# A change to a kernel

A Trainium2 kernel in raw Bass. Each change is traced through the code before it is run; then its result is given, and at the end why.

## The inputs

From the reference program:

~~~python
D_MODEL = 2048
BATCH = 1
SEQ = 256
DEPTH = 2
GRID_W = 64
CTX_LEN = 256
HD = 64
H_A = 8
D_A = H_A * HD
H_B = 12
HKV_B = 4
D_B = H_B * HD
KV_B = HKV_B * HD
H_C = 6
NOPE_C = 128
ROPE_DIM = 64
QK_C = NOPE_C + ROPE_DIM
V_C = 128
D_C = H_C * V_C
Q_LORA = 768
KV_LORA = 512
D_MIX = D_A + D_B + D_C
N_IN = 3 * D_A + D_B + 2 * KV_B + Q_LORA + KV_LORA + ROPE_DIM + D_MIX
NA_ROWS = 8
NA_COLS = 16
SW_WINDOW = 128
SW_BLOCK = 128
Q_BLOCK = 128
ROPE_BASE = 10000.0
ADA_SCALE = 0.5
EPS = 1e-6
NEG_INF = -1e30
DEPTH_2 = 1
N_META = 16
POOL_WIDTH = D_MODEL
POOL_WINDOWS = (2, 4, 8, 16)
N_POOL_GROUPS = len(POOL_WINDOWS)
POOL_GROUP = POOL_WIDTH // N_POOL_GROUPS
CONV_WIDTH = D_MODEL
CONV_K = 3
N_BRANCHES = 2
FFN_HIDDEN = ((8 * D_MODEL // 3 + 255) // 256) * 256
IN_PROJ_WIDTH = POOL_WIDTH + 3 * CONV_WIDTH + N_BRANCHES * D_MODEL
_drawn_inputs = setup_inputs
def setup_inputs(seed=0):
    out = dict(first_inputs(seed))
    for name, value in second_inputs(seed + 1).items():
        if name != "x":
            out[name + "_2"] = value
    return out
def setup_inputs(seed=0):
    import zlib
    import numpy as np
    out = dict(_drawn_inputs(seed))
    spreads = {}
    factors = {'norm_w': 8.0,
     'b_ada': 8.0,
     'qn_a': 8.0,
     'kn_a': 8.0,
     'rpb_a': 8.0,
     'qn_b': 8.0,
     'kn_b': 8.0,
     'sink_b': 8.0,
     'qa_norm': 8.0,
     'kva_norm': 8.0,
     'w_qb': 3.327,
     'qn_c': 8.0,
     'kn_c': 8.0,
     'norm_mix_g_2': 2.993,
     'b_gate_2': 8.0,
     'pool_scale_2': 47.021,
     'norm_ffn_g_2': 20.173,
     'norm_final_g_2': 7.772}
    for name, (base, spread) in spreads.items():
        noise = np.random.default_rng([zlib.crc32(name.encode()), seed]).standard_normal(out[name].shape)
        drawn = base * np.exp(spread * noise) if base else spread * noise
        out[name] = __import__('jax').numpy.asarray(drawn.astype(out[name].dtype))
    for name, factor in factors.items():
        out[name] = (out[name] * factor).astype(out[name].dtype)
    return out
~~~

## The kernel

This version passes the check below. Parts that the changes do not touch are left out, as marked.

~~~python
import concourse.bass as bass
import numpy as np
from concourse import mybir
F32 = mybir.dt.float32
F32R = mybir.dt.float32r
ALU = mybir.AluOpType
ACT = mybir.ActivationFunctionType
AXX = mybir.AxisListType.X
P = 128
D = 2048
DT = D // P
L = 256
DEPTH = 2
HD = 64
H_A, H_B, H_C = 8, 12, 6
NOPE, ROPE = 128, 64
QK_C = NOPE + ROPE
Q_LORA, KV_LORA = 768, 512
GRID_W, NA_COLS, NA_ROWS = 64, 16, 8
# ... lines 20 to 27 left out
WINDOWS = (2, 4, 8, 16)
# ... lines 29 to 50 left out
    at, out = 0, {}
# ... lines 52 to 63 left out
class Sig:
    known = False
    def __init__(self, nc, name, step=1):
        self.sem, self.step, self.n, self.table = nc.alloc_semaphore(name), step, 0, {}
    def up(self, *keys):
        self.n += self.step
        for k in keys:
            self.table[k if isinstance(k, tuple) else (k,)] = self.n
        return self.sem, self.step
    def at(self, *key):
        return self.sem, self.table[key] if Sig.known else 0
    def last(self):
        return self.sem, self.n
class Quiet:
    def then_inc(self, sem, step):
        return self
    def wait_ge(self, sem, n):
        return self
# ... lines 82 to 86 left out
    def __init__(self, kind, layer, index, kt, width, cols, n, x, pieces, source, ready=None):
        self.kind, self.layer, self.index, self.kt, self.width, self.cols = kind, layer, index, kt, width, cols
# ... lines 89 to 91 left out
        self.base = self.before = self.after = self.id = None
X_KINDS = ("ckv", "cq0", "cq1", "kvb", "qb", "ka", "qa", "va", "wqb", "wkvb")
def cols_of(a, n, step=HD):
# ... lines 95 to 107 left out
    for kind, cols, tt in (("ckv", cols_of(ckv, 512), tk), ("cq0", cols_of(cq, 512), tq),
                           ("cq1", cols_of(cq + 512, 256) + hb[8:], tq),
                           ("kvb", cols_of(kb, 256) + cols_of(vb, 256), tk), ("qb", hb[:8], tq),
                           ("ka", cols_of(ka, 512), tk), ("qa", cols_of(qa, 512), tq),
                           ("va", cols_of(va, 512), tk)):
# ... lines 113 to 153 left out
        self.kind, self.tile = UNITS[unit]
        self.layer, self.s, self.unit, self.stream, self.qt = layer, s, unit, stream, qt
# ... lines 156 to 166 left out
class Plan:
# ... lines 168 to 170 left out
        self.queue, self.at, self.left = [], 0, {}
        self.homes, self.before, self.more = [], [], []
# ... lines 173 to 190 left out
    def chunks(self, groups, made_before=0):
# ... lines 192 to 195 left out
        for g, after in zip(groups, groups[1:] + [None]):
# ... lines 197 to 199 left out
            made = made_before if g is groups[0] else 0
            for c in range(g.nch):
                if g.ready in ("h", "hn_mix", "hn_ffn", "cq", "y"):
# ... lines 203 to 205 left out
                    made = max(made, upto)
# ... lines 207 to 228 left out
        turn, last = list(range(RAW)), {}
# ... lines 230 to 349 left out
def build(nc, d):
    pl = make_plan()
    S = {}
    def sig(name, step=1):
        S[name] = Sig(nc, name, step)
# ... lines 355 to 357 left out
    a_ev, v_ev, p_ev, e_ev = sig("a_ev"), sig("v_ev"), sig("p_ev"), sig("e_ev")
    scored, turned, valued = sig("scored"), sig("turned"), sig("valued")
    maxed, normed, v_copied, a_copied, exped = (sig(n) for n in ("maxed", "normed", "v_copied", "a_copied", "exped"))
# ... lines 361 to 373 left out
        at = place[0]
# ... lines 375 to 379 left out
    def own(name, shape, dt=F32):
# ... lines 381 to 389 left out
    ssq = own("ssq", [P, 8, 8])
    rq = own("rq", [P, 4, 4])
    sk = own("sk", [P, 4])
    rope = own("rope", [P, 4, 2, 2 * HD])
# ... lines 394 to 399 left out
    TB = 2048
    place[0] += (ONE_AT - place[0]) % 256
    block = region(16 * TB * 2 + 256 + 32 * TB + 1024 + 12 * TB)
    HB = 16 * TB
# ... lines 404 to 407 left out
    bias = [sb(f"bias{t}", [P, 9, 256], F32, block + HB + 3 * TB + t * 9 * 1024) for t in range(2)]
# ... lines 409 to 414 left out
    VC = sb("vc", [P, 4, 768], F32, block + 6 * TB)
    KP = sb("kp", [P, 4, HD], F32, t_at + 32 * TB)
    s_at = t_at + 32 * TB + 1024
    SC = sb("scr", [P, 12, 512], F32, s_at)
# ... lines 419 to 445 left out
    PS = nc.alloc_psum_tensor("ps", [P, 8, 512], F32)
    def C(name, rows=P):
        a, b = CONST[name]
        return const[0:rows, a:b]
# ... lines 450 to 510 left out
    def arow_of(g):
        return SC[:, 11, :] if g < ADA_FIRST or g == ADA_BETWEEN else HF[:, 15, :]
    ada_opens = {8: 0, 21: 1}
    keys_last = [next(g for g in pl.groups if g.kind == "wkvb" and g.layer == l and g.index == 2) for l in range(DEPTH)]
    def ada_bank(g):
        return 6 + g % 2 if g < ADA_FIRST else 4 if g == ADA_BETWEEN else 7
    drains = {"z": "a", "kpe": "a", "ckv": "av", "cq0": "av", "cq1": "av", "kvb": "av", "qb": "av", "ka": "av",
              "qa": "av", "va": "a", "wqb": "av", "wkvb": "av", "wout": "v", "u": "a", "gc": "a", "ya": "v", "v": "v",
              "gb": "v", "ga": "a", "gbr": "a", "mix": "v", "wo": "v", "ffn": "av", "down": "v"}
    def norm_tiles(l):
        return {"qa": (T_QA, wq[:, 4 * l:4 * l + 1]), "ka": (T_KA, Pm("kn_a", l)),
                "qb": (T_QB, wq[:, 4 * l + 1:4 * l + 2]), "cq1": (T_QB + 4, wq[:, 4 * l + 1:4 * l + 2]),
# ... lines 523 to 528 stand in the diff
        if tag == 0:
            return SC[:, 5, :], [SC[:, 6, :], SC[:, 7, :]], 512, 3, DT - 4
        if tag == 1:
            return T[:, 0, :], [T[:, 2, :], T[:, 3, :]], N2, 3, DT - 4
        if tag == "wo":
            return T2[:, 0, 0:N2], [T2[:, 2, 0:N2], T2[:, 3, 0:N2]], L, 3, DT - 4
        return T4[:, 0, :], [T4[:, 2, :], T4[:, 3, :]], L, 3, DT - 4
    def square_source(tag, k):
        if tag == "x" or tag == 0:
            return T[:, k, :]
# ... lines 539 to 541 left out
    def sync_engine(SP):
        SP.dma_start(param[:, :], d["param"]).then_inc(*param_in.up("in"))
        for n, what in enumerate(pl.loads):
            h = pl.homes[n]
            if pl.before[n] is not None:
# ... lines 547 to 549 left out
                else:
                    SP.wait_ge(*lo.at(was[0].id, was[1]))
            elif h >= RAW:
                SP.wait_ge(*used.at("done", keys_last[(h - RAW) // RAW_ATT].id))
# ... lines 554 to 563 left out
    def tensor_engine(PE):
# ... lines 565 to 580 left out
        def ada_turn(g):
# ... lines 582 to 585 left out
            mm.then_inc(*e_ev.up(("ada", g)))
        def mean(tag, buf, first, last, *keys):
# ... lines 588 to 591 left out
            mm.then_inc(*e_ev.up(*keys))
# ... lines 593 to 616 left out
        def banks_left(g):
            for e in drains[g.kind]:
                PE.wait_ge(*{"a": a_ev, "v": v_ev, "p": p_ev}[e].at("free", g.id))
# ... lines 620 to 627 left out
        def chunk(g, c):
            m = g.m0 + c
            s = m % RING
            PE.wait_ge(*lo.at(g.id, c))
# ... lines 632 to 636 left out
            for j, k in enumerate(ks):
# ... lines 638 to 642 left out
                if g.kind in X_KINDS:
                    wh, wl = whi[:, s, w0:w0 + g.width], wlo[:, s, w0:w0 + g.width]
                    for t in range(g.n // P):
                        o = PS[:, g.base + t, 0:g.width]
# ... lines 647 to 650 left out
                else:
                    for t in range(g.width // P):
                        o = PS[:, g.base + t, 0:g.n]
                        w = slice(w0 + t * P, w0 + t * P + P)
                        if g.kind == "kpe":
                            PE.matmul(o, whi[:, s, w], xh, start=k == 0, stop=False)
                            mm = PE.matmul(o, whi[:, s, w], xl, start=False, stop=k == g.kt - 1)
                            continue
# ... lines 659 to 661 left out
            mm.then_inc(*used.up((g.id, c), *([("done", g.id)] if c == g.nch - 1 else [])))
        def evac(g, p):
            l = g.layer
            if g.kind == "kpe":
                if p == 0:
                    PE.wait_ge(*a_ev.at("kpt", l))
                    for t in range(4):
                        mm = PE.matmul(PS[:, g.base, t * P:t * P + HD], SC[:, 7, t * P:(t + 1) * P], C("fold"), start=True,
                                       stop=True)
                    mm.then_inc(*e_ev.up(("kpt", l)))
            elif g.kind in X_KINDS and g.kind != "va":
# ... lines 673 to 680 stand in the diff
                if g.kind == "wkvb":
                    PE.wait_ge(*p_ev.at("roped", *key))
                b = g.base + t
                if g.kind in ("wqb", "wkvb"):
                    step = QK_C if g.kind == "wqb" else P
                    for h in range(2):
                        PE.transpose(PS[:, b, h * P:h * P + P], q[:, step * h:step * h + P], ident)
                    mm = PE.transpose(PS[:, b, 2 * P:3 * P], r[:, 0:P], ident)
                else:
                    for i in range(2 if g.kind == "kvb" else 4):
                        mm = PE.transpose(PS[:, b, i * P:i * P + P], q[:, i * P:i * P + P], ident)
                mm.then_inc(*e_ev.up(("pb", *key)))
            elif g.kind in ("wout", "wo", "down"):
# ... lines 694 to 696 left out
                if k == npool:
                    PE.wait_ge(*p_ev.at("sq", tag, npool - 1))
                    PE.wait_ge(*v_ev.at("free", before_last(g).id))
                    mean(tag, acc, True, False, ("msq", tag, -1))
                if k >= npool:
                    PE.wait_ge(*a_ev.at("sq", tag, k))
                    mean(tag, bufs[k % 2], False, k == DT - 1, ("msq", tag, k))
        def before_last(g):
            return pl.groups[g.id - 1]
# ... lines 706 to 803 left out
    O_BANK = 6
# ... lines 805 to 820 left out
    def scalar_engine(AC):
# ... lines 822 to 838 left out
        def square(tag, k):
            acc, bufs, n, _, npool = squares_of(tag)
            src = square_source(tag, k)
# ... lines 842 to 850 left out
        def root(tag):
# ... lines 852 to 855 left out
            if rest:
                ins = AC.activation(ssq[0:rest, 0, full:full + 1], PS[0:rest, bank, full:full + 1], ACT.Sqrt,
                                    bias=C("eps", rest))
# ... lines 859 to 876 left out
        def evac(g, p):
# ... lines 878 to 901 left out
            elif g.kind == "u":
# ... lines 903 to 907 left out
                AC.activation(T2[:, 4 * (p % 2), 16 + N2 - g.n:16 + N2], PS[:, g.base + p, 0:g.n], ACT.Copy).then_inc(
                    *a_ev.up(("u", k), *([("free", gid)] if p == 3 else [])))
                AC.wait_ge(*v_ev.at("pool_sum", k))
                AC.activation(PH[:, k, 0:L], T2[:, 4 * (p % 2) + 3, 0:L], ACT.Copy).then_inc(*a_ev.up(("pooled", k)))
# ... lines 912 to 917 left out
            elif g.kind == "gb":
                k = 4 * g.index + p
                AC.wait_ge(*v_ev.at("conv_y", k))
                AC.activation(CHI[:, k, 0:L], T3[:, p % 2, 0:L], ACT.Copy).then_inc(*a_ev.up(("conv", k)))
            elif g.kind == "ga":
# ... lines 923 to 925 left out
                AC.activation(T3[:, 2 + p % 2, 0:L], PS[:, g.base + p, 0:L], ACT.Sigmoid,
                              bias=Pm("b_gate", k)).then_inc(
                    *a_ev.up(("ga", k), *([("free", gid)] if p == 3 else [])))
            elif g.kind == "gbr":
                if g.index:
                    AC.wait_ge(*v_ev.at("mix_read", g.index - 1))
                for m in range(4):
                    ins = AC.activation(G4[:, m, 0:L], PS[:, g.base + m, 0:L], ACT.Sigmoid,
                                        bias=Pm("b_gate", DT + 4 * g.index + m))
                ins.then_inc(*a_ev.up(("gbr", g.index), ("free", gid)))
            elif g.kind == "mix":
                k = 4 * g.index + p
                AC.wait_ge(*v_ev.at("mix_y", k))
                AC.activation(PH[:, k, 0:L], T3[:, p % 2, 0:L], ACT.Copy).then_inc(*a_ev.up(("mixed", k)))
            elif g.kind == "ffn":
# ... lines 941 to 945 left out
                AC.activation(T3[:, 2 + p, 0:L], PS[:, g.base + p, 0:L], ACT.Silu).then_inc(
                    *a_ev.up(("silu", f), *([("free", gid)] if p == 1 else [])))
                AC.wait_ge(*v_ev.at("ffn_y", f))
                AC.activation(FH[:, f, 0:L], T3[:, p, 0:L], ACT.Copy).then_inc(*a_ev.up(("ffn", f)))
        def kpe(g, p):
            l = g.layer
            if p == 0:
                AC.activation(SC[:, 7, :], PS[:, g.base, :], ACT.Copy).then_inc(*a_ev.up(("kpt", l)))
                AC.wait_ge(*e_ev.at("kpt", l))
            t = p
            AC.activation(SC[:, 5, t * HD:(t + 1) * HD], PS[:, g.base, t * P:t * P + HD], ACT.Copy).then_inc(
                *a_ev.up(("kp", l, t)))
            AC.activation(SC[:, 5, 256 + t * HD:256 + (t + 1) * HD], PS[:, g.base, t * P:t * P + HD], ACT.Square,
                          accum_out=sk[:, t:t + 1]).then_inc(
                *a_ev.up(("sk", l, t), *([("free", g.id)] if t == 3 else [])))
# ... lines 961 to 967 stand in the diff
                src = PS[:, g.base + t, :]
                if t % 2 in squared:
                    AC.wait_ge(*a_ev.at("read", *squared[t % 2]))
                squared[t % 2] = key
                if g.kind in ("ckv", "cq0"):
                    j = 2 if g.kind == "ckv" else 0
                    AC.activation(sq, src, ACT.Square, accum_out=rq[:, t, j:j + 1]).then_inc(*a_ev.up(("read", *key)))
                elif g.kind == "cq1":
                    AC.activation(sq[:, 0:256], src[:, 0:256], ACT.Square, accum_out=rq[:, t, 1:2])
                    AC.activation(sq[:, 256:512], src[:, 256:512], ACT.Square).then_inc(
                        *a_ev.up(("sqh", *key), ("read", *key)))
# ... lines 979 to 1002 stand in the diff
                key = (g.id, t)
                b = PS[:, g.base + t, :]
                tok = slice(P * t, P * t + P)
                lat = t < 2
                free = [("free", g.id)] if t == nt - 1 else []
                AC.wait_ge(*e_ev.at("pb", *key))
                def out(tile, n, src, scale):
                    o = T[:, tile:tile + n, tok]
                    i = b[:, src * P:(src + n) * P].rearrange("p (a b) -> p a b", b=P)
                    if scale is None:
                        return AC.activation(o, i, ACT.Copy)
                    return AC.activation(o, i, ACT.Copy, scale=scale)
# ... lines 1015 to 1020 left out
                elif g.kind == "cq1":
                    out(T_CQ + 4, 2, 0, None)
                    ins = out(T_QB + 4, 2, 2, None if lat else norm_tiles(l)["qb"][1])
                elif g.kind in ("qb", "kvb"):
                    tile, w_ = norm_tiles(l)[g.kind]
                    ins = out(tile, 2 if g.kind == "kvb" else 4, 0, None if lat else w_)
                elif g.kind in ("qa", "ka"):
                    tile, w_ = norm_tiles(l)[g.kind]
                    ins = out(tile, 4, 0, w_)
                elif g.kind == "wqb":
                    if g.index == 0 and t == 0:
                        AC.wait_ge(*v_ev.at("cq_lo", l, 5))
                    ins = out(T_QN + 2 * g.index, 2, 0, wq[:, 4 * l + 2:4 * l + 3])
                else:
# ... lines 1035 to 1040 stand in the diff
            AC.activation(rq[:, :, 2], rq[:, :, 2], ACT.Sqrt, bias=C("eps"), scale=1.0 / KV_LORA).then_inc(
                *a_ev.up(("rq_root", l)))
        def make_cq(l, k):
            n = L if l else 2 * L
            if k == 0:
                z_stored(AC, l)
            if k == 2:
                AC.wait_ge(*used.at("done", first_last[l].id))
            AC.activation(cq_parts(k)[0][:, 0:n], T[:, T_CQ + k, 0:n], ACT.Copy, scale=Pm("qa_norm", 6 * l + k)).then_inc(
                *a_ev.up(("cq", l, k)))
        def make_kv(l, k):
            AC.activation(ckv_parts(k)[0], T[:, T_CKV + k, :], ACT.Copy, scale=Pm("kva_norm", 4 * l + k)).then_inc(
                *a_ev.up(("ckv", l, k)))
        def make_y(l, j):
            n, y = L if l else 2 * L, Y_ORDER[j]
            if j == 0:
                AC.wait_ge(*valued.at(l, UNITS.index(("C", 2)), 0 if l else 1))
            if j == DT - 1:
                AC.wait_ge(*e_ev.at("ada", 19 if l == 0 else 23))
            AC.wait_ge(*y_made.at(l, *unit_of(l, y)))
            AC.activation(hl[l][0][:, j, 0:n], y_rows(y)[:, 0:n], ACT.Copy).then_inc(*a_ev.up(("y_hi", l, j)))
# ... lines 1062 to 1072 left out
        def att(l, slots, s):
            if 2 <= s < len(slots) + 2:
# ... lines 1075 to 1079 left out
                AC.activation(pt_of(t, 1)[:, :, P * t.qt:P * t.qt + P],
                              PS[:, 5, 0:t.nk].rearrange("p (a b) -> p a b", b=P), ACT.Copy).then_inc(
                    *a_copied.up((l, s - 2)))
        for st in pl.steps:
            if st[0] == "start":
                AC.wait_ge(*param_in.at("in"))
                AC.wait_ge(*p_ev.at("cond0"))
# ... lines 1087 to 1140 left out
    def vector_engine(VE):
        def mine(ins, *keys):
            return ins.then_inc(*v_ev.up(*keys))
        def split(m):
# ... lines 1145 to 1148 left out
            if g.kind == "kpe":
                v = whi[:, s, 0:width].rearrange("p (a b) -> p a b", b=P)[:, :, HD:P]
                w_ = raw_of(n)[:, 0:width].rearrange("p (a b) -> p a b", b=P)[:, :, HD:P]
# ... lines 1152 to 1218 left out
        def evac(g, p):
# ... lines 1220 to 1241 left out
            elif g.kind == "u":
                k, w_ = 4 * g.index + p, WINDOWS[g.index]
                base = 4 * (p % 2)
# ... lines 1245 to 1250 left out
                src, step = base, 1
                while step < w_:
                    dst = base + 1 + (src - base) % 2
                    a, b = 16 + N2 - g.n + 2 * step - 1, 16 + N2
                    VE.tensor_tensor(T2[:, dst, a:b], T2[:, src, a:b], T2[:, src, a - step:b - step], ALU.add).then_inc(
                        *v_ev.up())
                    VE.wait_ge(*v_ev.last())
                    src, step = dst, step * 2
                VE.scalar_tensor_tensor(T2[:, base + 3, 0:L], T2[:, src, 16 + META:16 + N2], 1.0 / w_,
                                        T2[:, base, 16 + META:16 + N2], ALU.mult, ALU.subtract).then_inc(
                    *v_ev.up(("pool_sum", k)))
                VE.wait_ge(*a_ev.at("pooled", k))
                VE.tensor_tensor(PL[:, k, 0:L], T2[:, base + 3, 0:L], PH[:, k, 0:L].bitcast(F32), ALU.subtract).then_inc(
# ... lines 1264 to 1275 left out
            elif g.kind == "gb":
# ... lines 1277 to 1287 left out
                VE.tensor_tensor(Y, Y, PS[:, g.base + p, 0:L], ALU.mult).then_inc(
# ... lines 1289 to 1297 left out
            elif g.kind == "mix":
# ... lines 1299 to 1304 left out
                VE.tensor_tensor(Y, PS[:, g.base + p, 0:L], G4[:, p, 0:L], ALU.mult).then_inc(
# ... lines 1306 to 1311 left out
            elif g.kind == "ffn":
                f = 2 * g.index + p
                Y = T3[:, p, 0:L]
                VE.wait_ge(*a_ev.at("silu", f))
                if f >= 2:
                    VE.wait_ge(*v_ev.at("ffn", f - 2))
                VE.tensor_tensor(Y, T3[:, 2 + p, 0:L], PS[:, g.base + 2 + p, 0:L], ALU.mult).then_inc(
                    *v_ev.up(("ffn_y", f), *([("free", gid)] if p == 1 else [])))
                VE.wait_ge(*a_ev.at("ffn", f))
# ... lines 1321 to 1327 stand in the diff
                src = PS[:, g.base + t, :]
                j = 1 + (g.id * 4 + t) % 6
# ... lines 1330 to 1341 stand in the diff
                        VE.tensor_copy(q[:, 0:256], src[:, 0:256])
                    s3 = sq[:, a:a + n * HD].rearrange("p (h c) -> p h c", c=HD)
                    VE.tensor_reduce(ssq[:, j, 0:n], s3, AXX, ALU.add).then_inc(*v_ev.up(("ss", *key)))
                    VE.wait_ge(*a_ev.at("root", *key))
                    VE.reciprocal(ssq[:, j, 0:n], ssq[:, j, 0:n]).then_inc(*v_ev.up())
                    VE.wait_ge(*v_ev.last())
                    q3 = q[:, a:a + n * HD].rearrange("p (h c) -> p h c", c=HD)
                    i3 = src[:, a:a + n * HD].rearrange("p (h c) -> p h c", c=HD)
                    VE.tensor_tensor(q3, i3, ssq[:, j, 0:n].unsqueeze(2).to_broadcast([P, n, HD]), ALU.mult).then_inc(
                        *v_ev.up(("normed", *key), *([] if g.kind in rope_kind and lat else [("made", *key)])))
                    if g.kind in rope_kind and lat:
                        VE.wait_ge(*p_ev.at("swapped", *key))
                        w_ = rope[:, rope_kind[g.kind], 0, t * HD:(t + 1) * HD].unsqueeze(1).to_broadcast([P, n, HD])
                        VE.tensor_tensor(q3, q3, w_, ALU.mult).then_inc(*v_ev.up())
# ... lines 1356 to 1417 stand in the diff
                    ins = VE.tensor_copy(o, i) if t < 2 else VE.tensor_scalar(o, i, w_, None, ALU.mult)
# ... lines 1419 to 1424 stand in the diff
            VE.reciprocal(rq[:, :, 0], rq[:, :, 0]).then_inc(*v_ev.up())
            VE.reciprocal(rq[:, :, 2], rq[:, :, 2]).then_inc(*v_ev.up(("rckv", l)))
            VE.wait_ge(*v_ev.last())
            VE.tensor_tensor(rq[:, :, 1], rq[:, :, 0], rq[:, :, 0], ALU.mult).then_inc(*v_ev.up())
            VE.tensor_tensor(rq[:, :, 3], rq[:, :, 2], rq[:, :, 2], ALU.mult).then_inc(*v_ev.up())
            VE.wait_ge(*v_ev.last())
        def make_cq(l, k):
            n = L if l else 2 * L
            a, b = cq_parts(k)
# ... lines 1434 to 1448 left out
        def score(l, slots, s):
            t = slots[s]
            for h in range(2):
# ... lines 1452 to 1454 left out
                if t.kind == "A" and t.tile == 0 and t.stream == 0 and h == 0:
                    VE.wait_ge(*p_ev.at("bias", l, t.qt))
# ... lines 1457 to 1460 left out
        def att(l, slots, s):
            if 1 <= s <= len(slots):
# ... lines 1463 to 1468 left out
                VE.reciprocal(st_[:, 2, :], st_[:, 1, :]).then_inc(*v_ev.up())
                VE.wait_ge(*v_ev.last())
                for h in range(2):
                    p_ = p_of(t, h)
                    VE.tensor_scalar(p_, p_, st_[:, 2, h:h + 1], None, ALU.mult).then_inc(*normed.up((l, s - 1, h)))
# ... lines 1474 to 1482 left out
            if t is not None:
# ... lines 1484 to 1486 left out
                for h, y in enumerate(ys):
# ... lines 1488 to 1490 left out
                    src = PS[:, O_BANK, 256 * h:256 * h + 256] if t.kind == "C" else PS[:, O_BANK, n]
                    ins = VE.tensor_tensor(y_rows(y)[:, n], src, ZB[:, i % 2, n], ALU.mult)
                ins.then_inc(*y_made.up((l, t.unit, t.stream)))
        for st in pl.steps:
# ... lines 1495 to 1534 left out
            elif st[0] == "rq":
                VE.tensor_tensor(rq[:, :, 0], rq[:, :, 0], rq[:, :, 1], ALU.add).then_inc(*v_ev.up(("rq_sum", st[1])))
            elif st[0] == "barrier":
                barrier(VE, "VE", st[1])
            elif st[0] == "final":
# ... lines 1540 to 1544 left out
                for j in range(4):
                    o = SCALED[:, 4 * j:4 * j + 4, :]
                    VE.tensor_tensor(o, o, T4[:, 1, 0:L].unsqueeze(1).to_broadcast([P, 4, L]), ALU.mult).then_inc(
# ... lines 1548 to 1552 left out
    def pool_engine(PO):
        def square(tag, k):
            acc, bufs, n, _, npool = squares_of(tag)
            if 1 <= k < npool:
                PO.wait_ge(*a_ev.at("sq", tag, k))
                if k > 1:
                    PO.wait_ge(*p_ev.last())
                PO.tensor_tensor(acc[:, 0:n], acc[:, 0:n], bufs[k % 2][:, 0:n], ALU.add).then_inc(*p_ev.up(("sq", tag, k)))
        def load_rope(l):
            PO.dma_start(rope[:, :, :, :].rearrange("p a b c -> p (a b c)"), d["rope"][l]).then_inc(*rope_in.up(l))
        def make_rope(l):
            PO.wait_ge(*rope_in.at(l))
            for j, name in enumerate(("cos", "sin")):
                v = rope[:, :, j, :]
                PO.tensor_tensor(v, v, C(name).unsqueeze(1).to_broadcast([P, 4, 2 * HD]), ALU.mult).then_inc(*p_ev.up())
            PO.wait_ge(*p_ev.last())
            for kind, scale in ((0, HD ** -0.5), (2, QK_C ** -0.5)):
                v = rope[:, kind, :, :]
                PO.tensor_scalar(v, v, float(scale), None, ALU.mult).then_inc(*p_ev.up(("rope", l)))
            PO.wait_ge(*p_ev.last())
        def swap(dst, src, n, kind, t, *keys):
            w_ = rope[:, kind, 1, t * HD:(t + 1) * HD].rearrange("p (b c) -> p b c", c=32)
            PO.wait_ge(*p_ev.last())
            for h in range(2):
                a, b = 16 * h, 16 * (1 - h)
                o = dst.rearrange("p h (b c) -> p h b c", c=32)[:, :, :, a:a + 16]
                i = src.rearrange("p h (b c) -> p h b c", c=32)[:, :, :, b:b + 16]
                ins = PO.tensor_tensor(o, i, w_[:, :, a:a + 16].unsqueeze(1).to_broadcast([P, n, 2, 16]), ALU.mult)
# ... lines 1581 to 1587 stand in the diff
            q, r = SC[:, 2 + t % 3, :], SC[:, 5 + t % 2, :]
            if g.kind in rope_kind and t < 2:
                a, n = heads_at[g.kind]
# ... lines 1591 to 1609 stand in the diff
            src = SC[:, 5, t * HD:(t + 1) * HD]
            if t >= 2:
                PO.tensor_copy(KP[:, t, :], src).then_inc(*p_ev.up(("kp", l, t), *([("free", g.id)] if t == 3 else [])))
                return
            r = SC[:, 6, t * HD:(t + 1) * HD]
            swap(r.unsqueeze(1), src.unsqueeze(1), 1, 3, t, ("kp_swap", l, t))
            PO.tensor_tensor(KP[:, t, :], src, rope[:, 3, 0, t * HD:(t + 1) * HD], ALU.mult).then_inc(*p_ev.up())
            PO.wait_ge(*p_ev.last())
            PO.tensor_tensor(KP[:, t, :], KP[:, t, :], r, ALU.add).then_inc(*p_ev.up(("kp", l, t)))
        def load_z(l, i):
# ... lines 1620 to 1623 left out
        def load_x(l, a, b):
            n, src = (L, d["x1"]) if l else (2 * L, d["x"])
            PO.dma_start(T[:, 16 + a:16 + b, 0:n], src[:, a:b, 0:n]).then_inc(*xo_in[a].up(l))
        def load_bias(l, t):
            PO.dma_start(bias[t][:, 0:8, :].rearrange("p a b -> p (a b)"), d["bias"][l, t]).then_inc(*bias_in[t].up(l))
            PO.memset(bias[t][:, 8, :], 0.0).then_inc(*p_ev.up())
        def mask_bias(l, t):
            PO.wait_ge(*bias_in[t].at(l))
            v = bias[t][:, 0:8, :].rearrange("p a (b c) -> p (a b) c", c=GRID_W)
            PO.tensor_tensor(v, v, C("cols").unsqueeze(1).to_broadcast([P, 4 * H_A, GRID_W]), ALU.add).then_inc(
                *p_ev.up(("bias", l, t)))
        for st in pl.steps:
            if st[0] == "start":
                PO.memset(cond[:, :, :], 0.0).then_inc(*p_ev.up(("cond0",)))
# ... lines 1638 to 1644 left out
            elif st[0] == "evac":
                g, p = st[1:]
                if g.kind == "z":
                    i = 4 * g.index + p
                    PO.wait_ge(*a_ev.at("z", g.layer, i))
                    PO.dma_start(d["z"][i][:, 0:g.n], SC[:, 8 + p, 0:g.n]).then_inc(*z_out[p].up((g.layer, g.index)))
# ... lines 1651 to 1699 left out
    for one in S.values():
        one.n = 0
# ... lines 1702 to 1738 left out
def pack(inputs):
# ... lines 1740 to 1761 left out
        at = 0
# ... lines 1763 to 1795 left out
    bias = np.zeros((DEPTH, 2, 2, GRID_W, H_A, 4, GRID_W), np.float32)
# ... lines 1797 to 1802 left out
    bias = bias.reshape(DEPTH, 2, P, H_A * 256)
    swap = [j + 16 if j % 32 < 16 else j - 16 for j in range(HD)]
    rope = np.zeros((DEPTH, P, 4, 2, 2, HD), np.float32)
# ... lines 1806 to 1808 left out
    rope = rope.reshape(DEPTH, P, 16 * HD)
    return {"stream": stream, "x": xT, "meta": metaT, "const": constants(), "param": par, "rope": rope, "bias": bias}
def program(nc, arrays):
    d = {n: nc.dram_tensor(f"in_{n}", v.shape, F32, kind="ExternalInput").ap() for n, v in arrays.items()}
    d["z"] = nc.dram_tensor("z_scratch", (DT, P, 512), F32, kind="Internal").ap()
    d["x1"] = nc.dram_tensor("x_scratch", (P, DT, 512), F32, kind="Internal").ap()
# ... lines 1815 to 1825 left out
~~~

## The check

Each version is built for the chip and then run in the instruction-level simulator with its race detector on. The run must end, and the outputs must be finite and agree with the reference within bounds. A version can fail by a data race, a semaphore race, a deadlock, NaN or inf, wrong values, a read of memory that it has not written, or a refusal by the build. The simulator fills memory that was never written with NaN and refuses most reads of bytes that still belong to an earlier tile. The race detector takes semaphore waits and drains, with what follows from them, as order. Queue order serves between TensorE's matmuls and transposes, except in the row-tile case below; on another engine it does not order a compute instruction's write after an earlier compute instruction's read, whatever the distance. It also counts as data races, when nothing orders them, two engines on one PSUM bank and 32-partition quadrant, reads included; two matmuls from different row tiles of one tiling mode into one bank and quadrant; and two Pool instructions in which different Q7 cores both read or both write the same 16 partitions, the cores being counted from each operand's start partition. A wait on an engine's compute instruction covers its earlier compute instructions. Most reads of SBUF or PSUM bytes last written under another tensor's name are refused, padding included.

## Change 1, to the kernel above

~~~diff
--- before.py
+++ after.py
@@ -523,6 +523,12 @@
                 "kvb": (T_KB, Pm("kn_b", l))}
     heads_at = {"qa": (0, 8), "ka": (0, 8), "qb": (0, 8), "cq1": (256, 4), "kvb": (0, 4)}
     rope_kind = {"qb": 0, "cq1": 0, "kvb": 1}
+    LATENT = ("wqb", "wkvb")
+    def made_of(t):
+        return SC[:, 2 + t if t < 3 else 7, :], SC[:, 5 + t % 2, 256 * (t // 2):256 * (t // 2) + 256]
+    def norms_of(g):
+        j, n = 1 + 2 * (g.id % 2), 2 * (g.n // P)
+        return [ssq[:, i, 0:n].rearrange("p (t h) -> p t h", h=2) for i in (j, j + 1)]
     def squares_of(tag):
         if tag == "x":
             return SC[:, 5, :], [SC[:, 6, :], SC[:, 7, :]], 512, 5, DT
@@ -673,8 +679,7 @@
                 t = p - 2
                 if t < 0:
                     return
-                q = SC[:, 2 + t % 3, :]
-                r = SC[:, 5 + t % 2, :]
+                q, r = made_of(t) if g.kind in LATENT else (SC[:, 2 + t % 3, :], SC[:, 5 + t % 2, :])
                 key = (g.id, t)
                 PE.wait_ge(*a_ev.at("read", *key))
                 PE.wait_ge(*v_ev.at("made", *key))
@@ -961,7 +966,9 @@
         squared = {}
         def heads(g, p):
             l, nt = g.layer, g.n // P
-            if p < nt:
+            if g.kind in LATENT and p < 2:
+                latent_heads(g, p)
+            elif g.kind not in LATENT and p < nt:
                 t = p
                 key = (g.id, t)
                 sq = SC[:, t % 2, :]
@@ -979,24 +986,13 @@
                 elif g.kind == "kvb":
                     AC.activation(sq[:, 0:256], src[:, 0:256], ACT.Square).then_inc(*a_ev.up(("sqh", *key)))
                     AC.activation(VB[:, t, :], src[:, 256:512], ACT.Copy).then_inc(*a_ev.up(("read", *key)))
-                elif g.kind == "wqb":
-                    AC.activation(sq[:, 0:384], src[:, 0:384], ACT.Square).then_inc(
-                        *a_ev.up(("sqh", *key), ("read", *key)))
-                elif g.kind == "wkvb":
-                    v = src.rearrange("p (h c) -> p h c", c=256)
-                    AC.activation(sq[:, 0:256].rearrange("p (h c) -> p h c", c=P), v[:, :, 0:P], ACT.Square).then_inc(
-                        *a_ev.up(("sqh", *key)))
-                    AC.wait_ge(*v_ev.at("rckv", l))
-                    AC.activation(VC[:, t, 2 * P * g.index:2 * P * g.index + 2 * P].rearrange("p (h c) -> p h c", c=P),
-                                  v[:, :, P:256], ACT.Copy, scale=rq[:, t, 2:3]).then_inc(*a_ev.up(("read", *key)))
                 else:
                     AC.activation(sq, src, ACT.Square).then_inc(*a_ev.up(("sqh", *key), ("read", *key)))
                 if g.kind not in ("ckv", "cq0"):
-                    n = heads_at[g.kind][1] if g.kind in heads_at else 2
-                    d_ = HD if g.kind in heads_at else QK_C
+                    n = heads_at[g.kind][1]
                     j = 1 + (g.id * 4 + t) % 6
                     AC.wait_ge(*v_ev.at("ss", *key))
-                    AC.activation(ssq[:, j, 0:n], ssq[:, j, 0:n], ACT.Sqrt, bias=C("eps"), scale=1.0 / d_).then_inc(
+                    AC.activation(ssq[:, j, 0:n], ssq[:, j, 0:n], ACT.Sqrt, bias=C("eps"), scale=1.0 / HD).then_inc(
                         *a_ev.up(("root", *key)))
             t = p - 2
             if t >= 0:
@@ -1035,6 +1031,29 @@
                     ins = AC.activation(HF[:, 2 * g.index:2 * g.index + 2, tok],
                                         b[:, 0:2 * P].rearrange("p (a b) -> p a b", b=P), ACT.Copy, scale=Pm("kn_n", l))
                 ins.then_inc(*a_ev.up(("pa", *key), *free))
+        def latent_heads(g, p):
+            l, nt = g.layer, g.n // P
+            if p == 0:
+                for t in range(nt):
+                    sq, src = SC[:, t % 2, :], PS[:, g.base + t, :]
+                    if t >= 2:
+                        AC.wait_ge(*v_ev.at("summed", g.id, t - 2))
+                    if g.kind == "wqb":
+                        AC.activation(sq[:, 0:384], src[:, 0:384], ACT.Square).then_inc(
+                            *a_ev.up(("sqh", g.id, t), ("read", g.id, t)))
+                    else:
+                        AC.activation(sq[:, 0:256].rearrange("p (h c) -> p h c", c=P),
+                                      src.rearrange("p (h c) -> p h c", c=256)[:, :, 0:P], ACT.Square).then_inc(
+                            *a_ev.up(("sqh", g.id, t)))
+                AC.wait_ge(*v_ev.at("ss", g.id))
+                AC.activation(norms_of(g)[0], norms_of(g)[0], ACT.Sqrt, bias=C("eps"), scale=1.0 / QK_C).then_inc(
+                    *a_ev.up(("root", g.id)))
+            elif g.kind == "wkvb":
+                AC.wait_ge(*v_ev.at("rckv", l))
+                for t in range(nt):
+                    AC.activation(VC[:, t, 2 * P * g.index:2 * P * g.index + 2 * P].rearrange("p (h c) -> p h c", c=P),
+                                  PS[:, g.base + t, :].rearrange("p (h c) -> p h c", c=256)[:, :, P:256], ACT.Copy,
+                                  scale=rq[:, t, 2:3]).then_inc(*a_ev.up(("read", g.id, t)))
         def latent_roots(l):
             AC.wait_ge(*v_ev.at("rq_sum", l))
             AC.activation(rq[:, :, 0], rq[:, :, 0], ACT.Sqrt, bias=C("eps"), scale=1.0 / Q_LORA)
@@ -1321,7 +1340,9 @@
                 VE.tensor_tensor(FL[:, f, 0:L], Y, FH[:, f, 0:L].bitcast(F32), ALU.subtract).then_inc(*v_ev.up(("ffn", f)))
         def heads(g, p):
             l, nt = g.layer, g.n // P
-            if p < nt:
+            if g.kind in LATENT and p < 2:
+                latent_heads(g, p)
+            elif g.kind not in LATENT and p < nt:
                 t = p
                 key = (g.id, t)
                 sq, q, r = SC[:, t % 2, :], SC[:, 2 + t % 3, :], SC[:, 5 + t % 2, :]
@@ -1330,12 +1351,10 @@
                 lat = t < 2
                 if t >= 3:
                     VE.wait_ge(*e_ev.at("pb", g.id, t - 3))
-                if t >= 2 and g.kind == "wqb":
-                    VE.wait_ge(*e_ev.at("pb", g.id, t - 2))
                 if g.kind in ("ckv", "cq0"):
                     VE.wait_ge(*a_ev.at("read", *key))
                     VE.tensor_copy(q, src).then_inc(*v_ev.up(("made", *key)))
-                elif g.kind in heads_at:
+                else:
                     a, n = heads_at[g.kind]
                     VE.wait_ge(*a_ev.at("sqh", *key))
                     if g.kind == "cq1":
@@ -1356,62 +1375,12 @@
                         VE.wait_ge(*v_ev.last())
                         VE.tensor_tensor(q3, q3, r[:, 0:n * HD].rearrange("p (h c) -> p h c", c=HD), ALU.add).then_inc(
                             *v_ev.up(("made", *key)))
-                else:
-                    VE.wait_ge(*a_ev.at("sqh", *key))
-                    if g.kind == "wqb":
-                        if g.index == 0 and t == 0:
-                            latent_norms(l)
-                        VE.tensor_reduce(ssq[:, j, 0:2], sq[:, 0:384].rearrange("p (h c) -> p h c", c=QK_C), AXX,
-                                         ALU.add).then_inc(*v_ev.up())
-                        VE.wait_ge(*v_ev.last())
-                        VE.tensor_scalar(ssq[:, j, 0:2], ssq[:, j, 0:2], rq[:, t, 1:2], None, ALU.mult).then_inc(
-                            *v_ev.up(("ss", *key)))
-                        VE.wait_ge(*a_ev.at("root", *key))
-                        VE.reciprocal(ssq[:, j, 0:2], ssq[:, j, 0:2]).then_inc(*v_ev.up())
-                        VE.wait_ge(*v_ev.last())
-                        VE.tensor_scalar(ssq[:, j, 2:4], ssq[:, j, 0:2], rq[:, t, 0:1], None, ALU.mult).then_inc(
-                            *v_ev.up())
-                        VE.wait_ge(*v_ev.last())
-                        f = ssq[:, j, 2:4].unsqueeze(2)
-                        s3 = src[:, 0:384].rearrange("p (h c) -> p h c", c=QK_C)
-                        q3 = q[:, 0:384].rearrange("p (h c) -> p h c", c=QK_C)
-                        if lat:
-                            VE.tensor_tensor(q3, s3, f.to_broadcast([P, 2, QK_C]), ALU.mult).then_inc(
-                                *v_ev.up(("normed", *key)))
-                            VE.wait_ge(*p_ev.at("swapped", *key))
-                            w_ = rope[:, 2, 0, t * HD:(t + 1) * HD].unsqueeze(1).to_broadcast([P, 2, HD])
-                            VE.tensor_tensor(r[:, P:2 * P].rearrange("p (h c) -> p h c", c=HD), q3[:, :, P:QK_C], w_,
-                                             ALU.mult).then_inc(*v_ev.up())
-                            VE.wait_ge(*v_ev.last())
-                            VE.tensor_tensor(r[:, 0:P], r[:, 0:P], r[:, P:2 * P], ALU.add).then_inc(
-                                *v_ev.up(("made", *key)))
-                        else:
-                            VE.tensor_tensor(r[:, 0:P].rearrange("p (h c) -> p h c", c=HD), s3[:, :, P:QK_C],
-                                             f.to_broadcast([P, 2, HD]), ALU.mult)
-                            VE.tensor_tensor(q3[:, :, 0:P], s3[:, :, 0:P], f.to_broadcast([P, 2, P]), ALU.mult).then_inc(
-                                *v_ev.up(("made", *key)))
-                    else:
-                        VE.tensor_reduce(ssq[:, j, 0:2], sq[:, 0:256].rearrange("p (h c) -> p h c", c=P), AXX,
-                                         ALU.add).then_inc(*v_ev.up())
-                        VE.wait_ge(*v_ev.last())
-                        VE.tensor_scalar(ssq[:, j, 0:2], ssq[:, j, 0:2], rq[:, t, 3:4], sk[:, t:t + 1], ALU.mult,
-                                         ALU.add).then_inc(*v_ev.up(("ss", *key)))
-                        VE.wait_ge(*a_ev.at("root", *key))
-                        VE.reciprocal(ssq[:, j, 0:2], ssq[:, j, 0:2]).then_inc(*v_ev.up(("rs", *key)))
-                        VE.wait_ge(*v_ev.last())
-                        VE.tensor_scalar(ssq[:, j, 2:4], ssq[:, j, 0:2], rq[:, t, 2:3], None, ALU.mult).then_inc(
-                            *v_ev.up())
-                        VE.wait_ge(*v_ev.last())
-                        VE.tensor_tensor(q[:, 0:256].rearrange("p (h c) -> p h c", c=P),
-                                         src.rearrange("p (h c) -> p h c", c=256)[:, :, 0:P],
-                                         ssq[:, j, 2:4].unsqueeze(2).to_broadcast([P, 2, P]), ALU.mult).then_inc(
-                            *v_ev.up(("made", *key)))
             t = p - 2
             if t >= 0:
                 key = (g.id, t)
                 free = [("free", g.id)] if t == nt - 1 else []
-                if g.kind in ("wqb", "wkvb"):
-                    VE.wait_ge(*a_ev.at("pa", *key))
+                if g.kind in LATENT:
+                    VE.wait_ge(*e_ev.at("pb", *key))
                     tile = (query_rope if g.kind == "wqb" else key_rope)(g.index)
                     w_ = wq[:, 4 * l + 3:4 * l + 4] if g.kind == "wqb" else Pm("kn_r", l)
                     o, i = tile[:, P * t:P * t + P], PS[:, g.base + t, 2 * P:3 * P]
@@ -1419,6 +1388,63 @@
                     ins.then_inc(*v_ev.up(("pv", *key), *free))
                 elif free:
                     v_ev.table["free", g.id] = v_ev.n
+        def latent_heads(g, p):
+            l, nt = g.layer, g.n // P
+            one, both = norms_of(g)
+            own, mine_ = (0, 1) if g.kind == "wqb" else (2, 3)
+            step = QK_C if g.kind == "wqb" else P
+            def factor(t, n):
+                return both[:, t, :].unsqueeze(2).to_broadcast([P, 2, n])
+            if p == 0:
+                if g.kind == "wqb" and g.index == 0:
+                    latent_norms(l)
+                for t in range(nt):
+                    VE.wait_ge(*a_ev.at("sqh", g.id, t))
+                    VE.tensor_reduce(one[:, t, :], SC[:, t % 2, 0:2 * step].rearrange("p (h c) -> p h c", c=step), AXX,
+                                     ALU.add).then_inc(*v_ev.up(("summed", g.id, t)))
+                VE.wait_ge(*v_ev.last())
+                squares = rq[:, 0:nt, mine_].unsqueeze(2).to_broadcast([P, nt, 2])
+                VE.tensor_tensor(one, one, squares, ALU.mult).then_inc(
+                    *v_ev.up(*([("ss", g.id)] if g.kind == "wqb" else [])))
+                if g.kind == "wkvb":
+                    VE.wait_ge(*v_ev.last())
+                    VE.tensor_tensor(one, one, sk[:, 0:nt].unsqueeze(2).to_broadcast([P, nt, 2]), ALU.add).then_inc(
+                        *v_ev.up(("ss", g.id)))
+                VE.wait_ge(*a_ev.at("root", g.id))
+                VE.reciprocal(one, one).then_inc(*v_ev.up(("rs", g.id)))
+                VE.wait_ge(*v_ev.last())
+                VE.tensor_tensor(both, one, rq[:, 0:nt, own].unsqueeze(2).to_broadcast([P, nt, 2]), ALU.mult).then_inc(
+                    *v_ev.up())
+                VE.wait_ge(*v_ev.last())
+                return
+            for t in range(nt):
+                q, r = made_of(t)
+                src = PS[:, g.base + t, :]
+                if g.kind == "wkvb":
+                    VE.tensor_tensor(q[:, 0:256].rearrange("p (h c) -> p h c", c=P),
+                                     src.rearrange("p (h c) -> p h c", c=256)[:, :, 0:P], factor(t, P),
+                                     ALU.mult).then_inc(*v_ev.up(("made", g.id, t)))
+                    continue
+                s3 = src[:, 0:384].rearrange("p (h c) -> p h c", c=QK_C)
+                q3 = q[:, 0:384].rearrange("p (h c) -> p h c", c=QK_C)
+                if t < 2:
+                    VE.tensor_tensor(q3, s3, factor(t, QK_C), ALU.mult).then_inc(*v_ev.up(("normed", g.id, t)))
+                else:
+                    VE.tensor_tensor(r[:, 0:P].rearrange("p (h c) -> p h c", c=HD), s3[:, :, P:QK_C], factor(t, HD),
+                                     ALU.mult)
+                    VE.tensor_tensor(q3[:, :, 0:P], s3[:, :, 0:P], factor(t, P), ALU.mult).then_inc(
+                        *v_ev.up(("made", g.id, t)))
+            if g.kind == "wqb":
+                for t in range(2):
+                    q, r = made_of(t)
+                    q3 = q[:, 0:384].rearrange("p (h c) -> p h c", c=QK_C)
+                    VE.wait_ge(*v_ev.at("normed", g.id, t))
+                    w_ = rope[:, 2, 0, t * HD:(t + 1) * HD].unsqueeze(1).to_broadcast([P, 2, HD])
+                    VE.tensor_tensor(r[:, P:2 * P].rearrange("p (h c) -> p h c", c=HD), q3[:, :, P:QK_C], w_,
+                                     ALU.mult).then_inc(*v_ev.up())
+                    VE.wait_ge(*p_ev.at("swapped", g.id, t))
+                    VE.wait_ge(*v_ev.last())
+                    VE.tensor_tensor(r[:, 0:P], r[:, 0:P], r[:, P:2 * P], ALU.add).then_inc(*v_ev.up(("made", g.id, t)))
         def latent_norms(l):
             nt = 2 if l else 4
             VE.wait_ge(*a_ev.at("rq_root", l))
@@ -1581,7 +1607,9 @@
             ins.then_inc(*p_ev.up(*keys))
         def heads(g, p):
             l, nt = g.layer, g.n // P
-            if p >= nt:
+            if g.kind in LATENT and p == 1:
+                latent_heads(g)
+            if g.kind in LATENT or p >= nt:
                 return
             t = p
             key = (g.id, t)
@@ -1591,19 +1619,21 @@
                 PO.wait_ge(*v_ev.at("normed", *key))
                 swap(r[:, 0:n * HD].rearrange("p (h c) -> p h c", c=HD),
                      q[:, a:a + n * HD].rearrange("p (h c) -> p h c", c=HD), n, rope_kind[g.kind], t, ("swapped", *key))
-            elif g.kind == "wqb" and t < 2:
-                PO.wait_ge(*v_ev.at("normed", *key))
+        def latent_heads(g):
+            l, nt = g.layer, g.n // P
+            if g.kind == "wkvb":
+                PO.wait_ge(*v_ev.at("rs", g.id))
+            for t in range(nt if g.kind == "wkvb" else 2):
+                q, r = made_of(t)
+                if g.kind == "wkvb":
+                    PO.tensor_tensor(r[:, 0:P].rearrange("p (h c) -> p h c", c=HD),
+                                     KP[:, t, :].unsqueeze(1).to_broadcast([P, 2, HD]),
+                                     norms_of(g)[0][:, t, :].unsqueeze(2).to_broadcast([P, 2, HD]), ALU.mult).then_inc(
+                        *p_ev.up(("roped", g.id, t)))
+                    continue
+                PO.wait_ge(*v_ev.at("normed", g.id, t))
                 swap(r[:, 0:P].rearrange("p (h c) -> p h c", c=HD),
-                     q[:, 0:384].rearrange("p (h c) -> p h c", c=QK_C)[:, :, P:QK_C], 2, 2, t, ("swapped", *key))
-            elif g.kind == "wkvb":
-                j = 1 + (g.id * 4 + t) % 6
-                PO.wait_ge(*v_ev.at("rs", *key))
-                if t >= 2:
-                    PO.wait_ge(*e_ev.at("pb", g.id, t - 2))
-                PO.tensor_tensor(r[:, 0:P].rearrange("p (h c) -> p h c", c=HD),
-                                 KP[:, t, :].unsqueeze(1).to_broadcast([P, 2, HD]),
-                                 ssq[:, j, 0:2].unsqueeze(2).to_broadcast([P, 2, HD]), ALU.mult).then_inc(
-                    *p_ev.up(("roped", *key)))
+                     q[:, 0:384].rearrange("p (h c) -> p h c", c=QK_C)[:, :, P:QK_C], 2, 2, t, ("swapped", g.id, t))
         def kpe(g, t):
             l = g.layer
             PO.wait_ge(*a_ev.at("kp", l, t))
~~~

### Trace

**Step 1. Hunks in order.**
- Head: adds `LATENT`, `made_of(t)` (q in SC row 2, 3, 4 or 7; r in half of row 5 or 6) and `norms_of(g)` (two `ssq` rows).
- PE `evac`: latent kinds take q and r from `made_of`.
- ACT `heads`: latent kinds go to `latent_heads` at p 0 and 1; the per-tile wqb and wkvb branches go.
- ACT `latent_heads`: p 0 does all squares and one root; p 1 copies V from PSUM into VC for wkvb.
- VE `heads`: latent branch removed; the tail wait `a_ev.at("pa", *key)` becomes `e_ev.at("pb", *key)`.
- VE `latent_heads`: batched norms at p 0, scaling from PSUM at p 1.
- Pool: latent work moves to p 1, without its `pb` wait.

**Step 2. Slots.** For nt = 4, q uses rows 2, 3, 4, 7. r uses row 5 `[0:256]`, row 6 `[0:256]`, row 5 `[256:512]`, row 6 `[256:512]`. All eight are distinct, so the in-group waits on `pb` t-3 and t-2 have nothing left to protect. Across latent groups, the VE tail waits `pb` for every t of the earlier group before the next p 0. The Pool's wkvb write waits `("rs", g.id)`, which VE issues after that tail. Row 7 was held by kpe's `kpt` copy, which PE reads; ACT waits `e_ev.at("kpt", l)`, and VE then waits a later ACT `sqh`. VE's write to row 7 is therefore ordered after the `kpt` users. Whether lines 419 to 445 alias these bytes is not printed.

**Step 3. `ssq`.** j is 1 or 3, so the rows are 1 and 2, or 3 and 4. The width is 2 * nt, 8 at most, against a shape of `[P, 8, 8]`. It fits. The Pool reads row j after `rs`; VE then writes only `both`, row j+1. Where the group two ids later is latent, it rewrites row j after `pb`, which PE issues behind `roped`. Closed there.

**Step 4. Squares at p 0.** ACT t=0 writes SC row 0 and t=1 row 1; t=2 waits `summed` 0 and t=3 waits `summed` 1. VE waits `sqh` for t=0 to 3 and reduces each. ACT then waits `("ss", g.id)` and VE waits `("root", g.id)`. Does this cycle? `summed` 0 needs only `sqh` 0, so no. `latent_norms` now runs before the first `sqh` wait. Earlier, ACT waited `ss` right after its own square, and VE made `ss` only after `rq_root`; that code could end only with `latent_roots` issued ahead, so no cycle appears there either. `sk` was written by ACT before `sqh`. The multiply has its own `last()` wait before the `sk` add.

**Step 5. Operands.** `rq[:, 0:nt, mine_].unsqueeze(2)` broadcasts to `[P, nt, 2]`, as `one` is shaped. `sk[:, 0:nt]` does the same. The scaling takes one PSUM input and one SBUF input. The Trainium skill's page on PSUM allows a VectorE instruction at most one tensor input from PSUM, and this has one. The Pool reads SBUF only.

**Step 6. wqb at p 1.** ACT's only PSUM reads of this group so far are the squares at p 0, all before `root`. VE reads the banks after `root`. The Pool's swap waits `normed` for t=0 and 1, and VE waits `swapped` before the add into `r[:, 0:P]`. PE then waits `made`. All accesses of each bank are in order up to the transposes.

**Step 7. wkvb at p 1.** Who reads `PS[:, g.base + t, :]`? ACT reads it in
`PS[:, g.base + t, :].rearrange("p (h c) -> p h c", c=256)[:, :, P:256], ACT.Copy`,
after waiting only `v_ev.at("rckv", l)`, a value reached at the first wqb of the layer. VE reads the same bank in
`src.rearrange("p (h c) -> p h c", c=256)[:, :, 0:P], factor(t, P)`.
The question is whether VE waits for ACT's copy. In the removed code, the copy with key `read` stood on ACT's queue before the `root` activation, and VE waited `root`, so the copy came first. Now `root` is given at p 0, ahead of the copies. VE's p 1 loop contains no `a_ev` wait at all: after `root` come reciprocal, `both`, then the four PSUM reads. ACT waits nothing new from VE between `root` and its copies.

For t=0, both engines read bank base+0 on all four quadrants, unordered; t=1 to 3 repeat this on base+1 to base+3. PE's later waits on `read` and `made` order PE after both, not the two against each other. The Trainium skill's page on PSUM says two different engines on one bank and quadrant collide even when both read, disjoint columns included. The check counts this as a data race.

**Step 8. The tail at p-2.** PE issues `("pb", *key)` after three transposes into bank b. ACT waits `e_ev.at("pb", *key)` and reads `b[:, 0:2 * P]` (wkvb) or two tiles through `out` (wqb). VE formerly waited `pa`, which ACT raises on that read. Now it waits only `pb` and reads `PS[:, g.base + t, 2 * P:3 * P]`. These are columns 0 to 255 and 256 to 383 of one bank, on all 128 partitions. Does another wait separate them? VE's only printed wait in the tail is `pb`; ACT's extra one is `cq_lo` for the first wqb tile, an older VE event. For t=0 both are released by the same `pb` increment. A pair of unordered reads on one bank follows for every latent tile, and wqb meets it too.

**Step 9. Remaining.** PE's reuse of the banks still waits `free` of both ACT and VE under `drains` "av", so the next group's matmuls are held. `pv` and `pa` keep their keys. The unprinted start of each `evac` could add a wait per call, but nothing printed hints at one between these accesses.

**Step 10. Weighing.** The slots, norms and semaphores hold. Two orders were lost with the removed waits: VE against ACT's V copy in wkvb, and VE against ACT on the transposed bank in both latent kinds. No wait in the printed code orders either pair, on any schedule. The wqb tail pair is met first. Values would probably stay right, so the forecast is a data race by PSUM bank conflict.

Verdict before the run: it fails with a data race (chance of passing: 5 in 100).

### Result

The version failed with a data race.

~~~text
PsumBankConflict: PSUM bank conflict (core 0): Activation READ(ps) and the earlier DVE READ(ps) both use PSUM bank 4, partitions 0-31, and nothing orders them: the earlier instruction is DVE instruction #303 and engine Activation is only synchronized with DVE instructions through #298.
Prior Instruction I-30606 : DVE TensorCopy wait:S[e_ev]>=40 out=[dt.float32@sb_hi_f_68_set+6144:[[8192, 128], [1, 128]]] in=[dt.float32@ps_set+2304:[[4096, 128], [1, 128]]]  update:S[v_ev]++1
Current Instruction I-25947 : ACT Activation wait:S[v_ev]>=138 out=[dt.float32@sb_T_74_set+11264:[[16384, 128], [512, 2], [1, 128]]] in=[dt.float32@ps_set+2048:[[4096, 128], [1, 256]], 0, dt.float32@sb_wq_54_set+2:[[8, 128], [1, 1]], 0] func=ActivationFunctionType.Copy  update:S[a_ev]++1
~~~

## Trying a fix

Step 8 found this fault: ps+2304 is the DVE tail copy of `2 * P:3 * P`, released at `e_ev` 40, and ps+2048 is Activation's tail read, waiting `v_ev` 138. Restoring `pa` orders them. Step 7's wkvb pair needs `read` before VE's scaling.

~~~diff
--- before.py
+++ after.py
@@ -1381,5 +1381,5 @@
                 free = [("free", g.id)] if t == nt - 1 else []
                 if g.kind in LATENT:
-                    VE.wait_ge(*e_ev.at("pb", *key))
+                    VE.wait_ge(*a_ev.at("pa", *key))
                     tile = (query_rope if g.kind == "wqb" else key_rope)(g.index)
                     w_ = wq[:, 4 * l + 3:4 * l + 4] if g.kind == "wqb" else Pm("kn_r", l)
@@ -1422,4 +1422,5 @@
                 src = PS[:, g.base + t, :]
                 if g.kind == "wkvb":
+                    VE.wait_ge(*a_ev.at("read", g.id, t))
                     VE.tensor_tensor(q[:, 0:256].rearrange("p (h c) -> p h c", c=P),
                                      src.rearrange("p (h c) -> p h c", c=256)[:, :, 0:P], factor(t, P),
~~~

VE's tail read now follows ACT's `pa`, and ACT raises that only after `pb`, so reuse of the q and r slots stays covered. In wkvb, `read` puts each V copy before VE's read of that bank. Neither wait closes a cycle: the copies need only `rckv`, and the `pa` wait stood there in the passing version. The remaining risk is a fault over row 7 or the wider r slots that left-out lines conceal. A pass is likely. Chance of passing: 87 in 100.

The patched version passed the check.

The run confirms that the patched version ends free of races in the simulator; it was not run on a chip. The patch cures the fault: ACT and VE now read each transposed bank in turn. It gives up their overlap there and undoes the change's `pb` tail wait, while the batched norms stay. The `read` wait mends the wkvb pair, but no run tested either hunk alone, so the need for that hunk rests on the code.

## Why change 1 failed

The check and the Trainium skill's page on PSUM give the deciding rule: two engines on one bank and 32-partition quadrant conflict, reads and disjoint columns included. Before the change, `VE.wait_ge(*a_ev.at("pa", *key))` protected the tail, and `root`, queued behind ACT's V copy, protected wkvb. On a chip, overlapping reads raise an error and mostly return wrong data, so the kernel can go wrong there too whenever the two reads overlap in time; that was not run.

The trace in hindsight. The forecast was right. Step 8 decided it, and step 10 rightly expected the wqb tail pair first; the `v_ev` wait in the message fits the older `cq_lo` event named in step 8. Step 10's "Values would probably stay right" was a guess, and for a chip a wrong one where the reads collide. Steps 2, 3 and 9 rest partly on left-out lines about aliases, group order and the start of `evac`. Step 7's wkvb pair is not in the message; the patched version orders it too, through `read`, so no run showed that pair failing by itself.

To carry over. When a wait is moved from one engine's event to an earlier producer's event, or a batch step moves a copy past the event another engine waits on, list every engine that accesses the same PSUM bank and 32-partition quadrant, and find what orders each pair of accesses by different engines, reads included.
